# A change to a kernel

A Trainium2 kernel in raw Bass. Each change is traced through the code before it is run; then its result is given, and at the end why.

## The inputs

From the reference program:

~~~python
D_MODEL = 1024
BATCH = 1
SEQ = 512
DEPTH = 1
DEC_BATCH = 1
DEC_SEQ = 1024
PAST_LEN = 128
D_RNN = 1280
N_LRU_BLOCKS = 8
LRU_BLOCK = D_RNN // N_LRU_BLOCKS
LRU_C = 8.0
LRU_CONV_W = 4
LRU_CONV_PAD = (2, 1)
HEAD_DIM = 128
N_HEADS = D_MODEL // HEAD_DIM
N_KV_HEADS = 2
GROUP = N_HEADS // N_KV_HEADS
WINDOW = 128
BLOCK = 128
N_BUCKETS = 32
MAX_DISTANCE = 128
Q_DIM = N_HEADS * HEAD_DIM
KV_DIM = N_KV_HEADS * HEAD_DIM
D_FF = 3 * D_MODEL
FFN_CONV_W = 3
FFN_CONV_PAD = (1, 1)
ALPHA = (2.0 * DEPTH) ** 0.25
BETA = (8.0 * DEPTH) ** -0.25
LN_EPS = 1e-5
NEG_INF = -1e30
SPLIT_SIZES = (D_RNN, D_RNN, Q_DIM, KV_DIM, KV_DIM, D_MODEL, D_MODEL)
SPLIT_IDX = tuple(sum(SPLIT_SIZES[:i + 1]) for i in range(len(SPLIT_SIZES) - 1))
D_IN = sum(SPLIT_SIZES)
V_OFF = 2 * D_RNN + Q_DIM + KV_DIM
kernel_name = "hybrid_rglru_swa_encoder"
~~~

The reference program's inputs, by name, type and shape:

~~~text
x_prompt: float32 [1, 512, 1024]
x_sample: float32 [1, 1024, 1024]
rel_table: float32 [32, 8]
w_in: float32 [1, 1024, 6144]
b_in: float32 [1, 6144]
w_lru_conv: float32 [1, 4, 1280]
b_lru_conv: float32 [1, 1280]
w_rg_a: float32 [1, 2, 8, 160, 160]
b_rg_a: float32 [1, 2, 8, 160]
w_rg_x: float32 [1, 2, 8, 160, 160]
b_rg_x: float32 [1, 2, 8, 160]
lru_lambda: float32 [1, 2, 1280]
w_lru_out: float32 [1, 1280, 1024]
attn_sink: float32 [1, 8]
w_attn_out: float32 [1, 1024, 1024]
w_o: float32 [1, 1024, 1024]
b_o: float32 [1, 1024]
ln1_g: float32 [1, 1024]
ln1_b: float32 [1, 1024]
w_up: float32 [1, 1024, 6144]
b_up: float32 [1, 6144]
w_ffn_conv: float32 [1, 3, 6144]
b_ffn_conv: float32 [1, 6144]
w_down: float32 [1, 3072, 1024]
b_down: float32 [1, 1024]
ln2_g: float32 [1, 1024]
ln2_b: float32 [1, 1024]
~~~

## The kernel

This version passes the check below. Parts that the changes do not touch are left out, as marked.

~~~python
import math
from contextlib import ExitStack, contextmanager
import numpy as np
import concourse.bass as bass
from concourse import mybir
F32 = mybir.dt.float32
F32R = mybir.dt.float32r
ALU = mybir.AluOpType
ACT = mybir.ActivationFunctionType
P = 128
D_MODEL = 1024
KD = D_MODEL // P
# ... lines 13 to 15 left out
REST = BLOCK_CH - P
HALF = P // REST
# ... lines 18 to 20 left out
GROUP = HEADS // KV
D_FF = 3 * D_MODEL
FT = D_FF // P
FG = 4
NG = FT // FG
CH = 512
SLAB = RT * P
GATEW = BLOCK_CH * 4
BAND = 3 * P
# ... lines 30 to 32 left out
EPS = 1e-5
NEG = -1e30
SEQS = (1024, 512)
NAMES = ("x_sample", "x_prompt")
TMAX = max(SEQS)
# ... lines 38 to 46 left out
EARLY = 4
# ... lines 48 to 63 left out
SLOT = UP_SLOT + DOWN_SLOT
# ... lines 65 to 90 left out
def build(nc, A, out):
    ctx = ExitStack()
    with ctx:
# ... lines 94 to 106 left out
        small = place("small", [P, 240])
        raw = [place(f"raw{i}", [P, SLAB]) for i in range(2)]
# ... lines 109 to 112 left out
        gs = place("gs", [96, GATEW], F32R)
# ... lines 114 to 130 left out
        X = [wide, narrow]
# ... lines 132 to 138 left out
        sig = [place(f"sig{i}", [P, TMAX]) for i in range(4)]
# ... lines 140 to 142 left out
        sig_rest = place("sig_rest", [P, TMAX])
# ... lines 144 to 160 left out
        bias = place("bias", [P, GROUP, BAND])
# ... lines 162 to 180 left out
        acc = place("acc", [P, TMAX // P, D_MODEL])
        at_h = spot[0]
        HH = place("HH", [P, FG, TMAX], F32R)
        HL = place("HL", [P, FG, TMAX], F32R)
        at_v = spot[0]
        v_raw = place("v_raw", [P, TMAX + 2])
# ... lines 187 to 192 stand in the diff
        part(at_v)
        g2 = place("g2", [P, D_MODEL])
        part(at_v + 2 * TMAX * 4)
        b2 = place("b2", [P, D_MODEL])
        part(at_h + 3 * TMAX * 4)
        g1_row = place("g1_row", [P, D_MODEL])
# ... lines 199 to 212 left out
        ps = ctx.enter_context(nc.psum_tensor("ps", [P, 8, CH], F32))
# ... lines 214 to 223 left out
        z_dram = [scratch(f"z_dram{q}", (KD, P, T)) for q, T in enumerate(SEQS)]
        def sem(name):
            return ctx.enter_context(nc.semaphore(name))
        class PerSeq:
            every = []
            def __init__(self, name):
                self.sem = sem(name)
# ... lines 231 to 236 stand in the diff
        w_saved = [sem(f"w_saved{i}") for i in range(5)]
        wo_saved = sem("wo_saved")
        gs_saved = sem("gs_saved")
        w_landed = [sem(f"w_landed{i}") for i in range(13)]
        split_done = sem("split_done")
        pool_step = sem("pool_step")
        slab_done = sem("slab_done")
        consts_in = sem("consts_in")
        consts_ready = sem("consts_ready")
        rel_mm = sem("rel_mm")
        rel_evac = sem("rel_evac")
        rel_stored = sem("rel_stored")
        exp_lam = sem("exp_lam")
        dve_step = sem("dve_step")
        act_step = sem("act_step")
        phase_end = sem("phase_end")
        x_landed = [sem(f"x_landed{i}") for i in range(KD // 2)]
# ... lines 254 to 275 stand in the diff
        qkv_split = PerSeq("qkv_split")
        bias_in = PerSeq("bias_in")
# ... lines 278 to 297 left out
        prod_taken = PerSeq("prod_taken")
        mix_split = PerSeq("mix_split")
# ... lines 300 to 311 left out
        up_evac = PerSeq("up_evac")
        conv_done = PerSeq("conv_done")
        gelu_done = PerSeq("gelu_done")
        h_split = PerSeq("h_split")
# ... lines 316 to 322 stand in the diff
        def ln_stat(t):
            return small[:, sm + 8 * t:sm + 8 * t + 8]
# ... lines 325 to 327 left out
        class Order:
            def __init__(self, eng, s):
                self.eng, self.sem, self.count, self.turns = eng, s, 0, 0
            def __call__(self, ins):
                self.count += 1
                ins.then_inc(self.sem, 1)
                self.eng.wait_ge(self.sem, self.turns + self.count)
            @contextmanager
            def loop(self, n, per):
                before = self.count
                with self.eng.Fori(0, n) as i:
# ... lines 339 to 342 left out
                self.count = before + n * per
        def end_phase(eng, number, wait=True):
# ... lines 345 to 357 stand in the diff
            return 2 * T <= TMAX
        def side(buf, jj, T):
            at = (jj % 2) * T if is_short(T) else 0
            return buf[:, at:at + T]
        def side_user(h, jj, T):
            back = 2 if is_short(T) else 1
            k = HALF * h + jj - back
            return None if k < 0 else 5 * (k // HALF) + k % HALF
        REST_TILE = HALF
# ... lines 367 to 378 left out
        def feature_tile(h, jj):
            return BLOCKS + h if jj == REST_TILE else HALF * h + jj
        def behind_gates(h, jj):
            at = slab_at[("gates", h, jj)] + 1
            out = []
            while at < len(order_lru) and order_lru[at][0] != "gates":
                out.append(order_lru[at])
# ... lines 386 to 402 stand in the diff
        def square(d, T):
            if is_short(T):
                return sq[:, d * T:(d + 1) * T]
            return (sq, sig_rest)[d][:, 0:T]
        def store_y(eng, q, T, h, jj):
            tile, number = feature_tile(h, jj), 5 * h + jj
            eng.wait_ge(y_ready[q], number + 2)
            eng.dma_start(yh_dram[q][tile, :, :], tau[number % 2][1][:, 0:T]).then_inc(y_stored[q], 16)
            eng.dma_start(yl_dram[q][tile, :, :], tau[number % 2][0][:, 0:T]).then_inc(y_stored[q], 16)
        with nc.Block() as block:
            @block.sync
            def _(sp):
                def load(s, slot, src, width=D_MODEL):
                    sp.wait_ge(split_done, s + 1)
                    sp.dma_start(raw[slot][:, 0:width], src).then_inc(raw_in[slot], 16)
                def save(s, slot, width=D_MODEL):
                    sp.wait_ge(split_done, s + 3)
                    sp.dma_start(w_split[s, :, :, 0:width], slabs[0][slot][:, :, 0:width].bitcast(F32)).then_inc(
                        w_saved[slot] if slot < 5 else wo_saved, 16)
                def fetch(free, s, slot, width=D_MODEL):
                    sp.wait_ge(slab_done, free)
# ... lines 424 to 432 stand in the diff
                    if jj:
                        store_y(sp, q, T, h, jj - 1)
                T = SEQS[0]
                width_of = [GATEW if e[0] == "gates" else D_MODEL for e in order_lru]
                for n, (kind, h, jj) in enumerate(order_lru):
                    if kind == "gates":
                        load(n, n % 2, A["w_gate"][HALF * h + jj, :, :], GATEW)
                        sp.dma_start(gs_raw[:, :], A["w_gate_rest"][HALF * h + jj, :, :]).then_inc(stack_in, 16)
                    else:
                        load(n, n % 2, A["w_" + kind][feature_tile(h, jj), :, :])
                    if n >= 2:
                        save(n - 2, n % 2, width_of[n - 2])
                        if order_lru[n - 2][0] == "gates":
                            blk = HALF * order_lru[n - 2][1] + order_lru[n - 2][2]
                            sp.dma_start(gs_dram[blk, :, :], gs[:, :].bitcast(F32)).then_inc(gs_saved, 16)
# ... lines 448 to 450 left out
                def two_at_a_time(phase, array, width, width_ahead):
                    s0 = first_slab(0, phase)
                    for k in range(2):
                        load(s0 + k, k, array[k, :, :], width)
                        save(s0 + k - 2, k, width_ahead)
                        if phase == "attn" and order_lru[s0 + k - 2][0] == "gates":
                            sp.dma_start(gs_dram[blk, :, :], gs[:, :].bitcast(F32)).then_inc(gs_saved, 16)
# ... lines 458 to 525 left out
            def _(pool):
# ... lines 527 to 546 left out
                if True:
# ... lines 548 to 567 left out
                    for k in range(KD):
# ... lines 569 to 577 left out
                        pool.tensor_tensor(tail, raw[k % 2][:, 0:D_MODEL], head.bitcast(F32), ALU.subtract).then_inc(split_done, 1)
                        pool.wait_ge(split_done, s0 + k + 3)
                    s0 = first_slab(q, "mlp")
                    def split_mlp(s, n, landed, free, saves):
# ... lines 582 to 586 left out
                        pool.sem_inc(split_begun, 1)
                        order(pool.tensor_scalar(half(0, slot, 0)[:, 0:D_MODEL], raw[n % 2][:, 0:D_MODEL], 1.0, 1.0, ALU.mult, ALU.mult))
                        pool.tensor_tensor(half(0, slot, 1)[:, 0:D_MODEL], raw[n % 2][:, 0:D_MODEL],
                                           half(0, slot, 0)[:, 0:D_MODEL].bitcast(F32), ALU.subtract).then_inc(split_done, 1)
# ... lines 591 to 600 left out
                    with order.loop(NG - 1, 12) as i:
                        for n in range(12):
                            s = s0 + 12 + 12 * i + n
                            split_mlp(s, n, 16 * ((s0 + 12) // 2 + 6 * i + n // 2 + 1), s + 3 - slot_user(n),
                                      use(0, "mlp", n, i + 1) - 1)
                q, T = 1, SEQS[1]
                for k in range(KD):
                    x_q, head, tail = (z[:, k, 0:T] for z in (x_in[q], *X[q]))
# ... lines 609 to 614 stand in the diff
                def bank(group, c):
                    return ps[:, 2 * group + c, :]
                def product(group, T, nk, lhs, rhs, ready=None):
                    last = None
                    for k in range(nk):
                        if ready:
                            ready(k)
                        for n, (wl, xl) in enumerate(((0, 0), (0, 1), (1, 0))):
                            for c in chunks(T):
                                last = nc.tensor.matmul(bank(group, c), lhs(wl, k), rhs(xl, k, c),
# ... lines 625 to 633 left out
                def x_rhs(t, k, c):
                    return X[q][t][:, k, c * CH:(c + 1) * CH]
                def project(group, T, phase, n, nk=KD, rhs=x_rhs, ready=None, g=0):
# ... lines 637 to 644 stand in the diff
                            nc.tensor.matmul(ps[:, hd, :], rel_tab[:, hd * P:(hd + 1) * P], onehot[:, :],
                                             start=True, stop=True).then_inc(rel_mm, 1)
                        pe.wait_ge(rel_evac, HEADS)
                    s0 = first_slab(q, "lru")
                    def proj(e, ready=None):
                        p, n = proj_at[e], slab_at[e]
                        pe.wait_ge(proj_evac[q], p + 1)
                        project(p % 2, T, "lru", n, ready=ready)
                    def gates(h, jj):
                        n = slab_at[("gates", h, jj)]
                        blk = HALF * h + jj
                        slab_in(q, "lru", n)
                        if q:
                            pe.wait_ge(stack_in, 16 * (BLOCKS + blk + 1))
# ... lines 659 to 674 stand in the diff
                        if e[0] == "gates":
                            gates(e[1], e[2])
                        elif e == order_lru[0]:
                            proj(e, lambda k: pe.wait_ge(x_split, KD * q + k + 1))
                        else:
                            proj(e)
                    for m in range(EARLY):
# ... lines 682 to 690 stand in the diff
                    for kv in range(KV):
                        for n in range(EARLY if kv == 0 else 0, 6):
                            g = 6 * kv + n
# ... lines 694 to 707 left out
                        for t in range(nb):
                            last = nc.tensor.transpose(ps[:, 4 + t // 4, (t % 4) * P:(t % 4 + 1) * P],
                                                       qkv[(6 * kv + 5) % 2][:, t * P:(t + 1) * P], ident[:, :])
                        last.then_inc(v_turned[q], 1)
                        pe.wait_ge(qkv_split[q], 5 * (kv + 1))
                        pe.wait_ge(v_split[q], kv + 1)
                        def scores(n, heads):
                            lo, hi = max(0, n - 1), min(nb, n + 2)
                            blk = kv * nb + n
                            for hd in heads:
                                if GROUP * blk + hd >= 2:
                                    pe.wait_ge(scores_out[q], GROUP * blk + hd - 1)
                                for i, (a, b) in enumerate(((QH, KH), (QH, KL), (QL, KH))):
                                    last = nc.tensor.matmul(ps[:, hd % 2, 0:(hi - lo) * P], a[:, hd, n * P:(n + 1) * P],
                                                            b[:, lo * P:hi * P], start=(i == 0), stop=(i == 2))
                                last.then_inc(scores_full[q], 1)
                        def mixture_gates(n, side):
# ... lines 725 to 732 left out
                            for k in range(KD):
                                for i, (wl, xl) in enumerate(((0, 0), (0, 1), (1, 0))):
                                    last = nc.tensor.matmul(ps[:, 2 + side, :],
# ... lines 736 to 740 left out
                        def turn(n):
# ... lines 742 to 745 left out
                            for i in range(hi - lo):
                                if n:
                                    pe.wait_ge(pt_split[q], before)
                                for hd in range(GROUP):
                                    last = nc.tensor.transpose(ps[:, 4 + i, hd * P:(hd + 1) * P],
                                                               probs[blk % 2][:, hd, i * P:(i + 1) * P], ident[:, :])
                                last.then_inc(probs_turned[q], 1)
                        def mix_values(n):
# ... lines 754 to 758 left out
                            for i in range(hi - lo):
                                pe.wait_ge(pt_split[q], before + i + 1)
                                for j, (a, b) in enumerate(((VH, PTH), (VH, PTL), (VL, PTH))):
                                    last = nc.tensor.matmul(ps[:, 7, :], a[:, lo + i, :], b[:, i, :],
# ... lines 763 to 841 left out
                    def up_half(n, side):
# ... lines 843 to 846 left out
                        for k in range(KD):
# ... lines 848 to 852 left out
                            for i, (wl, xl) in enumerate(((0, 0), (0, 1), (1, 0))):
                                last = nc.tensor.matmul(dst, half(q, SLOT[n], wl)[:, k * P:(k + 1) * P],
# ... lines 855 to 857 left out
                    def down_part(g, tt, kk):
# ... lines 859 to 861 left out
                        for n, (wl, xl) in enumerate(((0, 0), (0, 1), (1, 0))):
                            for f in range(2):
                                last = nc.tensor.matmul(ps[:, 2 * pair + f, :], (HH, HL)[xl][:, kk, tt * P:(tt + 1) * P],
# ... lines 865 to 867 left out
                    def down(g, first):
                        for kk in range(FG):
                            for tt in range(first):
# ... lines 871 to 875 left out
                                last = down_part(g, tt, kk)
                                if tt == nt - 1:
                                    last.then_inc(slab_done, 1)
                                elif kk == FG - 1:
                                    last.then_inc(down_full[q], 1)
                        for tt in range(first, nt):
                            if tt >= 4:
                                pe.wait_ge(down_added[q], nt * g + tt - 2)
                            elif tt >= 2:
                                pe.wait_ge(up_evac[q], 8 * g + 7 + tt)
                            for kk in range(FG):
                                last = down_part(g, tt, kk)
                                if tt == nt - 1:
                                    last.then_inc(slab_done, 1)
                                elif kk == FG - 1:
                                    last.then_inc(down_full[q], 1)
# ... lines 892 to 904 left out
                    for n in range(2 * FG):
                        up(NG - 1, n)
                    down(NG - 1, nt // 4 + 1)
                    if q + 1 < len(SEQS):
                        q += 1
                        for n in range(AHEAD):
                            pe.wait_ge(down_added[q - 1], nt * NG + n)
# ... lines 912 to 924 stand in the diff
                                      A[f"xT{q}"][2 * i:2 * i + 2, :, :].rearrange("k p t -> p k t")).then_inc(x_landed[i], 16)
                def head_of_x(q, k):
                    act.wait_ge(x_landed[k // 2], 16 * (q + 1))
                    A1(X[q][0][:, k, 0:SEQS[q]], x_in[q][:, k, 0:SEQS[q]], ACT.Copy).then_inc(x_head_done, 1)
                act.dma_start(cols[:, :], A["cols"]).then_inc(consts_in, 16)
                act.dma_start(ident[:, :], A["ident"]).then_inc(consts_in, 16)
# ... lines 931 to 940 stand in the diff
                        for hd in range(HEADS):
                            act.wait_ge(rel_mm, hd + 1)
                            A1(rel_row[:, hd, :], ps[:, hd, :], ACT.Copy).then_inc(rel_evac, 1)
# ... lines 944 to 946 left out
                        A1(lam_t[1], lam_t[0], ACT.Exp, scale=-1.0).then_inc(exp_lam, 1)
                        for k in range(KD):
# ... lines 949 to 955 stand in the diff
                        A1(dst, psum(n % 2, T), func, bias=b).then_inc(proj_evac[q], 1)
                    def take_channels(h, jj):
                        e, k = ("u", h, jj), HALF * h + jj
                        tile, number = feature_tile(h, jj), channel_at[(h, jj)]
                        if number:
                            act.wait_ge(raw_read[q], number)
                        take_projection(e, u_raw[:, 2:T + 2], ACT.Identity, col("b_u", tile))
                        act.wait_ge(proj_evac[q], proj_at[e] + 3)
                        if jj == REST_TILE:
                            if h:
                                act.wait_ge(input_gated[q], 5)
                        elif k >= 2:
                            act.wait_ge(input_gated[q], 5 * ((k - 2) // HALF) + (k - 2) % HALF + 1)
                        A1((ur if jj == REST_TILE else u[jj % 2])[:, 0:T], u_raw[:, 0:T], ACT.Identity, scale=col("conv_w", tile),
                           bias=col("conv_b", tile)).then_inc(conv_begun[q], 1)
                    def take_gelu(h, jj):
                        last = 5 * (h - 1) + HALF if jj == REST_TILE else side_user(h, jj, T)
                        if last is not None and last >= 0:
                            act.wait_ge(y_ready[q], last + 2)
# ... lines 975 to 978 left out
                    def decays(h, jj, r):
                        n, tile = 5 * h + jj, feature_tile(h, jj)
                        for d in range(2):
                            act.wait_ge(y_stored[q], 32 * n)
                            A1(tau[n % 2][d][:, 0:T], r[d], ACT.Tanh, scale=decay_n[:, bass.ds(d * RT + tile, 1)]).then_inc(decay_done[q], 1)
                        for d in range(2):
                            act.wait_ge(decay_done[q], 6 * n + d + 1)
                            A1(r[d], r[d], ACT.Exp, scale=decay_p[:, bass.ds(d * RT + tile, 1)]).then_inc(decay_done[q], 1)
                        for d in range(2):
                            act.wait_ge(decay_done[q], 6 * n + d + 3)
                            if d and jj < REST_TILE and not is_short(T):
                                act.wait_ge(rest_moved[q], 64 * (HALF * h + jj + 2))
                            A1(square(d, T), r[d], ACT.Square).then_inc(decay_done[q], 1)
                    def roots(h, jj):
                        n = 5 * h + jj
                        for d in range(2):
                            act.wait_ge(q_ready[q], 2 * n + d + 1)
# ... lines 996 to 1003 stand in the diff
                        for jj in range(HALF):
                            blk = HALF * h + jj
                            last = side_user(h, jj, T)
                            for m in range(4):
# ... lines 1008 to 1018 stand in the diff
                            decays(h, jj, [side(r, jj, T) for r in sig[0:2]])
                            if jj == HALF - 1:
                                store_y(act, q, T, h, jj - 1)
                            if h and jj == 0:
                                store_y(act, q, T, 0, REST_TILE)
                            roots(h, jj)
                            if jj < HALF - 1:
                                for e in behind_gates(h, jj):
                                    take(*e)
                        take("g", h, HALF - 1)
                        act.wait_ge(rest_moved[q], 64 * (HALF * h + HALF + 1))
# ... lines 1030 to 1033 left out
                        store_y(act, q, T, h, HALF - 1)
                        if h == 0:
                            take("u", 1, 1)
                            stack_rests(act, q, T, 1, 0)
# ... lines 1038 to 1043 stand in the diff
                    def mix_gate(m, slab, src):
                        act.wait_ge(slab_done, slab + 3)
                        if m >= 2:
                            act.wait_ge(mix_stored[m % 2][q], 16 * (m // 2))
                        A1(mix_out[m % 2][:, 0:T], src, ACT.Identity, bias=col("b_mix", m)).then_inc(mix_taken[q], 1)
# ... lines 1049 to 1051 left out
                    for kv in range(KV):
# ... lines 1053 to 1056 left out
                        for n in range(6):
                            g = 6 * kv + n
                            act.wait_ge(slab_done, s0 + KV_AT[kv] + n + 3)
                            group = n if g < EARLY else g % 2
# ... lines 1061 to 1065 left out
                            if n < GROUP:
                                A1(qkv[g % 2][:, 0:T], psum(group, T), ACT.Identity, scale=SCALE,
                                   bias=q_bias[:, GROUP * kv + n:GROUP * kv + n + 1]).then_inc(qkv_evac[q], 1)
                            else:
                                A1(qkv[g % 2][:, 0:T], psum(group, T), ACT.Identity,
                                   bias=col("b_qkv", 8 + 2 * (n - GROUP) + kv)).then_inc(qkv_evac[q], 1)
# ... lines 1072 to 1076 left out
                        def exps(n):
                            lo, hi = max(0, n - 1), min(nb, n + 2)
                            blk = kv * nb + n
                            stat = small[:, sm + 24 * (blk % 2):sm + 24 * (blk % 2) + 24]
                            act.wait_ge(shift_ready[q], blk + 1)
                            for hd in range(GROUP):
                                A1(probs[blk % 2][:, hd, 0:(hi - lo) * P], probs[blk % 2][:, hd, 0:(hi - lo) * P], ACT.Exp,
                                   bias=stat[:, 4 + hd:5 + hd], accum_out=stat[:, 8 + hd:9 + hd]).then_inc(act_step, 1)
# ... lines 1085 to 1172 left out
                    def normalise_token_tile(tt):
                        stat = ln_stat(tt % 4)
                        act.wait_ge(norm_ready[q], tt + 1)
                        A1(acc[:, tt, :], acc[:, tt, :], ACT.Identity, scale=stat[:, 3:4],
                           bias=stat[:, 4:5]).then_inc(normed[q], 1)
                    def take_back(half):
                        for k in range(KD):
# ... lines 1180 to 1183 left out
                            A1(x1[g % 2][:, 0:TH], ps[:, 4 + 2 * half + k % 2, 0:TH], ACT.Identity, scale=col("ln1_g", k),
                               bias=col("ln1_b", k)).then_inc(x1_made[q], 1)
                    for tt in range(nt):
# ... lines 1187 to 1191 left out
                        A1(ln_stat(tt % 4)[:, 2:3], ln_stat(tt % 4)[:, 1:2], ACT.Sqrt).then_inc(std_ready[q], 1)
# ... lines 1193 to 1199 left out
                    act.wait_ge(pads_clear[q], 6)
                    with act.Fori(0, NG) as g:
                        for n in range(FG):
                            for k, dst in enumerate((v_raw, g_raw)):
                                act.wait_ge(slab_done, s0 + 12 * g + 2 * n + k + 3)
                                act.wait_ge(conv_done[q], 2 * FG * g + 2 * n + k + 1)
                                A1(dst[:, 1:T + 1], psum(k, T), ACT.Identity,
                                   bias=col("b_up", FT * k + FG * g + n)).then_inc(up_evac[q], 1)
                            act.wait_ge(conv_done[q], 2 * FG * g + 2 * n + 4)
                            A1(g_conv[:, 0:T], g_conv[:, 0:T], ACT.Gelu_apprx_tanh).then_inc(gelu_done[q], 1)
                    act.dma_start(g2[:, :], A["ln2_g"].partition_broadcast(P)).then_inc(affine_in[q], 16)
                    if q + 1 < len(SEQS):
                        load_x(q + 1)
                    act.wait_ge(h_split[q], FG * NG)
                    act.dma_start(b2[:, :], A["ln2_b"].partition_broadcast(P)).then_inc(affine_in[q], 16)
                    if q + 1 < len(SEQS):
                        for k in range(KD):
# ... lines 1217 to 1237 stand in the diff
                V = nc.vector
                def psum(group, T):
                    return ps[:, 2 * group:2 * group + T // CH, :].rearrange("p a b -> p (a b)")
                def tell(ins, s, value):
                    ins.then_inc(s, 1)
                    dve.wait_ge(s, value)
                def log_sigmoid_of_lambda():
# ... lines 1245 to 1257 left out
                    order(V.scalar_tensor_tensor(out=t0, in0=t0, scalar=1.0, in1=s, op0=ALU.add, op1=ALU.mult))
                    order(V.tensor_scalar(t0, t0, -2.0, None, ALU.mult))
                    order(V.scalar_tensor_tensor(out=t0, in0=lam, scalar=0.0, in1=t0, op0=ALU.min, op1=ALU.add))
                    order(V.tensor_scalar(decay_p, t0, 8.0, None, ALU.mult))
                    order(V.tensor_scalar(decay_n, t0, -8.0, None, ALU.mult))
                def tail_of_x(q, k):
                    dve.wait_ge(x_head_done, KD * q + k + 1)
# ... lines 1265 to 1277 stand in the diff
                            tail_of_x(0, k)
                    s0 = first_slab(q, "lru")
                    tell(V.memset(u_raw[:, 0:2], 0.0), pads_clear[q], 1)
                    tell(V.memset(u_raw[:, T + 2:T + 4], 0.0), pads_clear[q], 2)
                    def convolve(h, jj):
                        number, tile = channel_at[(h, jj)], feature_tile(h, jj)
                        dst = ur if jj == REST_TILE else u[jj % 2]
                        dve.wait_ge(conv_begun[q], number + 1)
                        for k in range(1, 4):
                            ins = V.scalar_tensor_tensor(out=dst[:, 0:T], in0=u_raw[:, k:k + T], scalar=col("conv_w", RT * k + tile),
# ... lines 1288 to 1297 left out
                    def decay_steps(h, jj, r, i, chan):
# ... lines 1299 to 1301 left out
                        for d in range(2):
                            dve.wait_ge(decay_done[q], 6 * n + 5 + d)
# ... lines 1304 to 1306 left out
                    def recur(h, jj, r, i, gate):
                        n = 5 * h + jj
                        tau_j = [t[:, 0:T] for t in tau[n % 2]]
                        for d in range(2):
                            dve.wait_ge(root_done[q], 2 * n + d + 1)
# ... lines 1312 to 1315 left out
                        dve.wait_ge(proj_evac[q], proj_at[("g", h, jj)] + 3)
                        order(V.tensor_tensor(tau_j[0], tau_j[0], gate, ALU.mult))
                        dve.wait_ge(y_stored[q], 32 * (n + 1))
# ... lines 1319 to 1326 left out
                    for h in range(2):
                        for jj in range(HALF):
                            blk = HALF * h + jj
# ... lines 1330 to 1336 stand in the diff
                            if jj < HALF - 1 and blk + 2 < BLOCKS:
                                convolve((blk + 2) // HALF, (blk + 2) % HALF)
                        dve.wait_ge(rest_moved[q], 64 * (HALF * h + HALF + 1))
# ... lines 1340 to 1343 left out
                            split_channels(1, REST_TILE)
                        recur(h, REST_TILE, r_i[0:2], r_i[2:4], gelu_gr[:, 0:T])
# ... lines 1346 to 1351 stand in the diff
                            g = 6 * kv + n
                            hd, tl = (QH[:, n, 0:T], QL[:, n, 0:T]) if n < GROUP else (KH[:, 0:T], KL[:, 0:T])
# ... lines 1354 to 1357 left out
                            tell(V.tensor_tensor(tl, qkv[g % 2][:, 0:T], hd.bitcast(F32), ALU.subtract),
# ... lines 1359 to 1365 left out
                        def shift(n):
# ... lines 1367 to 1370 left out
                            stat = small[:, sm + 24 * (blk % 2):sm + 24 * (blk % 2) + 24]
# ... lines 1372 to 1383 left out
                        def normalise(n):
# ... lines 1385 to 1387 left out
                            stat = small[:, sm + 24 * (blk % 2):sm + 24 * (blk % 2) + 24]
# ... lines 1389 to 1437 left out
                    def statistics(src, stat, stats6, announce, value):
                        for half in range(2):
                            order(V.bn_stats(stats6[:, 6 * half:6 * half + 6], src[:, CH * half:CH * (half + 1)]))
                        order(V.bn_aggr(stat[:, 0:2], stats6))
                        tell(V.tensor_scalar(stat[:, 1:2], stat[:, 1:2], EPS, None, ALU.add), announce, value)
# ... lines 1443 to 1446 left out
                    stats6 = small[:, sm + 48:sm + 60]
# ... lines 1448 to 1495 left out
                    def pair(g, n):
                        for k, (src, dst) in enumerate(((v_raw, v_conv), (g_raw, g_conv))):
                            tile = FT * k + FG * g + n
                            dve.wait_ge(up_evac[q], 2 * FG * g + 2 * n + k + 3)
# ... lines 1500 to 1503 left out
                            tell(V.scalar_tensor_tensor(out=dst[:, 0:T], in0=src[:, 2:T + 2], scalar=col("fconv_w", 4 * FT + tile),
                                                        in1=dst[:, 0:T], op0=ALU.mult, op1=ALU.add),
                                 conv_done[q], 2 * FG * g + 2 * n + k + 3)
                        dve.wait_ge(gelu_done[q], FG * g + n + 1)
                        order(V.tensor_tensor(v_conv[:, 0:T], v_conv[:, 0:T], g_conv[:, 0:T], ALU.mult))
                        if n == 0:
                            dve.wait_ge(slab_done, s0 + 12 * g + 2)
# ... lines 1511 to 1522 stand in the diff
                        order(V.scalar_tensor_tensor(out=acc[:, tt, :], in0=acc[:, tt, :], scalar=ALPHA, in1=g1_row[:, :],
                                                     op0=ALU.mult, op1=ALU.mult))
                        order(V.tensor_tensor(acc[:, tt, :], acc[:, tt, :], down_row[:, :], ALU.add))
# ... lines 1526 to 1538 left out
                    with order.loop(NG - 2, FG * 6) as i:
                        for n in range(FG):
                            pair(i + 1, n)
                        for tt in range(nt):
                            add_down(i + 1, tt)
                    for n in range(FG):
                        pair(NG - 1, n)
# ... lines 1546 to 1560 stand in the diff
    return blocks // nb * pt_before(nb, nb) + pt_before(blocks % nb, nb)
def bucket_onehot():
    rel = np.arange(RELW) - 255
# ... lines 1564 to 1636 left out
~~~

## The check

Each version is built for the chip and then run in the instruction-level simulator with its race detector on. The run must end, and the outputs must be finite and agree with the reference within bounds. A version can fail by a data race, a semaphore race, a deadlock, NaN or inf, wrong values, a read of memory that it has not written, or a refusal by the build. The simulator fills memory that was never written with NaN and refuses most reads of bytes that still belong to an earlier tile.

## Change 1, to the kernel above

~~~diff
--- before.py
+++ after.py
@@ -187,6 +187,8 @@
         g_raw = place("g_raw", [P, TMAX + 2])
         v_conv = place("v_conv", [P, TMAX])
         g_conv = place("g_conv", [P, TMAX])
+        squares = g_conv
+        eps = small[:, 112:113]
         for i in range(2, 5):
             W.append(place(f"W{i}", [P, 2, D_MODEL], F32R))
         W += lanes
@@ -231,6 +233,8 @@
                 PerSeq.every.append(self.sem)
             def __getitem__(self, q):
                 return self.sem
+        def of_each(name):
+            return [sem(f"{name}_{q}") for q in range(len(SEQS))]
         raw_in = [sem(f"raw_in{i}") for i in range(2)]
         stack_in = sem("stack_in")
         split_begun = sem("split_begun")
@@ -254,22 +258,22 @@
         x_head_done = sem("x_head_done")
         x_split = sem("x_split")
         cleared = sem("cleared")
-        pads_clear = PerSeq("pads_clear")
-        proj_evac = PerSeq("proj_evac")
-        gate_full = PerSeq("gate_full")
-        gate_evac = PerSeq("gate_evac")
-        raw_read = PerSeq("raw_read")
-        u_split = PerSeq("u_split")
-        stack_moved = PerSeq("stack_moved")
-        rest_moved = PerSeq("rest_moved")
-        conv_begun = PerSeq("conv_begun")
-        input_gated = PerSeq("input_gated")
-        decay_done = PerSeq("decay_done")
-        q_ready = PerSeq("q_ready")
-        root_done = PerSeq("root_done")
-        scan_done = PerSeq("scan_done")
-        y_ready = PerSeq("y_ready")
-        y_stored = PerSeq("y_stored")
+        pads_clear = of_each("pads_clear")
+        proj_evac = of_each("proj_evac")
+        gate_full = of_each("gate_full")
+        gate_evac = of_each("gate_evac")
+        raw_read = of_each("raw_read")
+        u_split = of_each("u_split")
+        stack_moved = of_each("stack_moved")
+        rest_moved = of_each("rest_moved")
+        conv_begun = of_each("conv_begun")
+        input_gated = of_each("input_gated")
+        decay_done = of_each("decay_done")
+        q_ready = of_each("q_ready")
+        root_done = of_each("root_done")
+        scan_done = of_each("scan_done")
+        y_ready = of_each("y_ready")
+        y_stored = of_each("y_stored")
         mix_taken = PerSeq("mix_taken")
         mix_stored = [PerSeq(f"mix_stored{i}") for i in range(2)]
         qkv_evac = PerSeq("qkv_evac")
@@ -316,7 +320,7 @@
         down_full = PerSeq("down_full")
         down_added = PerSeq("down_added")
         affine_in = PerSeq("affine_in")
-        var2 = PerSeq("var2")
+        mean2 = PerSeq("mean2")
         std2 = PerSeq("std2")
         out_ready = PerSeq("out_ready")
         out_stored = [sem(f"out_stored{i}") for i in range(2)]
@@ -345,13 +349,6 @@
             eng.drain().then_inc(phase_end, 1)
             if wait:
                 eng.wait_ge(phase_end, 3 * number)
-        def between(eng, q, clears):
-            if clears:
-                for s in PerSeq.every:
-                    eng.sem_clear(s)
-                eng.sem_inc(cleared, 1)
-            eng.wait_ge(cleared, q)
-            eng.drain()
         def chunks(T):
             return range(T // CH)
         def is_short(T):
@@ -386,17 +383,21 @@
                 at += 1
             return out
         phases = ["lru", "attn", "mlp"]
-        def stored_early(q):
-            return sum(T // P - 2 for T in SEQS[:q + 1])
+        def out_before(q):
+            return sum(T // P // 2 for T in SEQS[:q])
         def end_of(q, phase):
             return q * len(phases) + phases.index(phase) + 1
+        def gate_banks(T):
+            return 4 if is_short(T) else 2
+        def gate_bank(i, T):
+            return 4 + i % 4 if is_short(T) else 4 + 2 * (i % 2)
         def stack_rests(eng, q, T, h, jj):
             eng.wait_ge(u_split[q], channel_at[(h, REST_TILE)] + 1)
             rows = slice(REST * jj, REST * (jj + 1))
             for n, src in enumerate((ur_head, ur_tail, ur_head)):
                 eng.dma_start(u_stack[REST * n:REST * (n + 1), 0:T].bitcast(F32), src[rows, 0:T].bitcast(F32)).then_inc(stack_moved[q], 16)
         def move_rest_gates(eng, q, T, h, jj):
-            eng.wait_ge(gate_evac[q], 5 * (HALF * h + jj + 1) + 2)
+            eng.wait_ge(gate_evac[q], 5 * (HALF * h + jj + 1) + gate_banks(T))
             for m in range(4):
                 eng.dma_start(sigr[m][REST * jj:REST * (jj + 1), 0:T],
                               sig_rest[REST * m:REST * (m + 1), 0:T]).then_inc(rest_moved[q], 16)
@@ -424,9 +425,6 @@
                     sp.dma_start(slabs[1][slot][:, :, 0:width].bitcast(F32), w_split[s, :, :, 0:width]).then_inc(w_landed[slot], 16)
                 def moves_of_block(q, T, h, jj):
                     if jj == 0:
-                        if q and h == 0:
-                            sp.wait_ge(cleared, q)
-                            sp.drain()
                         sp.wait_ge(y_ready[q], 5 * h + 1)
                     move_rest_gates(sp, q, T, h, jj)
                     stack_rests(sp, q, T, h, jj + 1)
@@ -609,6 +607,10 @@
                     pool.wait_ge(x_head_done, KD * q + k + 1)
                     pool.tensor_tensor(tail, x_q, head.bitcast(F32), ALU.subtract).then_inc(x_split, 1)
                     pool.wait_ge(x_split, KD * q + k + 1)
+                pool.wait_ge(phase_end, 3 * end_of(0, "mlp"))
+                for s in PerSeq.every:
+                    pool.sem_clear(s)
+                pool.sem_inc(cleared, 1)
             @block.tensor
             def _(pe):
                 pe.sem_inc(slab_done, 2)
@@ -637,8 +639,6 @@
                     slab_in(q, phase, n, g)
                     product(group, T, nk, slab_lhs(slot_of(q, phase, n)), rhs, ready).then_inc(slab_done, 1)
                 for q, T in enumerate(SEQS):
-                    if q:
-                        between(pe, q, False)
                     if q == 0:
                         pe.wait_ge(consts_in, 64)
                         for hd in range(HEADS):
@@ -659,16 +659,16 @@
                         pe.wait_ge(u_split[q], channel_at[(h, jj)] + 1)
                         pe.wait_ge(stack_moved[q], 48 * (blk + 1))
                         for m in range(5):
-                            group = 2 + (5 * blk + m) % 2
+                            first = gate_bank(5 * blk + m, T)
                             pe.wait_ge(gate_evac[q], 5 * blk + m + 1)
                             w = [half(q, slot_of(q, "lru", n), t) for t in range(2)]
                             ut = (u_head, u_tail)
                             for i, (wl, xl) in enumerate(((0, 0), (0, 1), (1, 0))):
                                 for c in chunks(T):
-                                    nc.tensor.matmul(bank(group, c), w[wl][:, m * P:(m + 1) * P],
+                                    nc.tensor.matmul(ps[:, first + c, :], w[wl][:, m * P:(m + 1) * P],
                                                      ut[xl][:, c * CH:(c + 1) * CH], start=(i == 0), stop=False)
                             for c in chunks(T):
-                                last = nc.tensor.matmul(bank(group, c), gs[:, m * P:(m + 1) * P],
+                                last = nc.tensor.matmul(ps[:, first + c, :], gs[:, m * P:(m + 1) * P],
                                                         u_stack[:, c * CH:(c + 1) * CH], start=False, stop=True)
                             last.then_inc(gate_full[q] if m < 4 else slab_done, 1)
                     for e in order_lru[AHEAD if q else 0:]:
@@ -682,9 +682,11 @@
                         if m < 2:
                             pe.wait_ge(proj_evac[q], 20 + m + 1)
                         else:
-                            pe.wait_ge(gate_evac[q], 40 + m - 2 + 1)
+                            pe.wait_ge(gate_evac[q], 41 if m == 2 else 40 + gate_banks(T) - 1 if is_short(T) else 42)
                         project(m, T, "attn", m)
                     end_phase(pe, end_of(q, "lru"))
+                    if q:
+                        pe.wait_ge(cleared, 1)
                     s0 = first_slab(q, "attn")
                     nb = T // P
                     per_block = 2 // len(chunks(T))
@@ -912,13 +914,16 @@
                             project(n, SEQS[q], "lru", n,
                                     ready=lambda k: pe.wait_ge(x_split, KD * q + k + 1))
                         q -= 1
-                    end_phase(pe, end_of(q, "mlp"))
+                    end_phase(pe, end_of(q, "mlp"), wait=False)
             @block.scalar
             def _(act):
                 order = Order(act, act_step)
                 A1 = nc.scalar.activation
                 def psum(group, T):
                     return ps[:, 2 * group:2 * group + T // CH, :].rearrange("p a b -> p (a b)")
+                def gate_psum(i, T):
+                    first = gate_bank(i, T)
+                    return ps[:, first:first + T // CH, :].rearrange("p a b -> p (a b)")
                 def load_x(q):
                     for i in range(KD // 2):
                         act.dma_start(x_in[q][:, 2 * i:2 * i + 2, 0:SEQS[q]],
@@ -931,10 +936,7 @@
                 act.dma_start(onehot[:, :], A["onehot"]).then_inc(consts_in, 16)
                 act.dma_start(rel_tab[:, :], A["rel_tab"]).then_inc(consts_in, 16)
                 for q, T in enumerate(SEQS):
-                    if q:
-                        between(act, q, True)
-                    for s, n in ((proj_evac, 2), (gate_evac, 2), (rest_moved, 64), (y_stored, 32),
-                                 (up_evac, 2)):
+                    for s, n in ((proj_evac, 2), (gate_evac, gate_banks(T)), (rest_moved, 64), (y_stored, 32)):
                         act.sem_inc(s[q], n)
                     if q == 0:
                         load_x(0)
@@ -949,7 +951,6 @@
                             head_of_x(0, k)
                         act.wait_ge(rel_stored, 16)
                     s0 = first_slab(q, "lru")
-                    act.wait_ge(pads_clear[q], 2)
                     def take_projection(e, dst, func, b):
                         n = proj_at[e]
                         act.wait_ge(slab_done, s0 + slab_at[e] + 3)
@@ -996,8 +997,6 @@
                             A1(tau[n % 2][d][:, 0:T], tau[n % 2][d][:, 0:T], ACT.Sqrt).then_inc(root_done[q], 1)
                     take("u", 0, REST_TILE)
                     take("u", 0, 0)
-                    if q:
-                        act.wait_ge(out_stored[1], 16 * 2 * q)
                     stack_rests(act, q, T, 0, 0)
                     take("u", 0, 1)
                     for h in range(2):
@@ -1008,11 +1007,11 @@
                                 act.wait_ge(gate_full[q], 4 * blk + m + 1)
                                 if last is not None:
                                     act.wait_ge(scan_done[q], 2 * last + 4)
-                                A1(side(sig[m], jj, T), psum(2 + (5 * blk + m) % 2, T), ACT.Sigmoid,
+                                A1(side(sig[m], jj, T), gate_psum(5 * blk + m, T), ACT.Sigmoid,
                                    bias=col("b_gate", 8 * m + blk)).then_inc(gate_evac[q], 1)
                             act.wait_ge(slab_done, s0 + slab_at[("gates", h, jj)] + 3)
                             act.wait_ge(rest_moved[q], 64 * (blk + 1))
-                            A1(sig_rest[:, 0:T], psum(2 + (5 * blk + 4) % 2, T), ACT.Sigmoid,
+                            A1(sig_rest[:, 0:T], gate_psum(5 * blk + 4, T), ACT.Sigmoid,
                                bias=col("b_gate_rest", blk)).then_inc(gate_evac[q], 1)
                             if jj == HALF - 1:
                                 move_rest_gates(act, q, T, h, jj)
@@ -1038,6 +1037,9 @@
                     store_y(act, q, T, 1, REST_TILE)
                     act.wait_ge(y_stored[q], 32 * (RT + 1))
                     end_phase(act, end_of(q, "lru"))
+                    if q:
+                        act.wait_ge(cleared, 1)
+                    act.sem_inc(up_evac[q], 2)
                     s0 = first_slab(q, "attn")
                     nb = T // P
                     per_block = 2 // len(chunks(T))
@@ -1217,21 +1219,22 @@
                             head_of_x(q + 1, k)
                     def store_out(tt):
                         act.wait_ge(out_ready[q], tt + 1)
-                        act.dma_start(out[q][tt * P:(tt + 1) * P, :], acc[:, tt, :]).then_inc(out_stored[tt >= nt - 2], 16)
+                        act.dma_start(out[q][tt * P:(tt + 1) * P, :], raw[tt % 2][:, 0:D_MODEL]).then_inc(out_stored[tt % 2], 16)
                     for tt in range(nt):
                         stat = small[:, sm + 8 * (tt % 2):sm + 8 * (tt % 2) + 8]
-                        act.wait_ge(var2[q], tt + 1)
-                        A1(stat[:, 2:3], stat[:, 1:2], ACT.Sqrt).then_inc(std2[q], 1)
+                        act.wait_ge(mean2[q], tt + 1)
+                        order(A1(squares[:, :], acc[:, tt, :], ACT.Square, bias=stat[:, 1:2], accum_out=stat[:, 4:5]))
+                        A1(stat[:, 2:3], stat[:, 4:5], ACT.Sqrt, scale=1.0 / D_MODEL, bias=eps).then_inc(std2[q], 1)
                         if tt:
                             store_out(tt - 1)
                     store_out(nt - 1)
-                    act.wait_ge(out_stored[0], 16 * (stored_early(q)))
+                    if q + 1 == len(SEQS):
+                        for k in range(2):
+                            act.wait_ge(out_stored[k], 16 * (out_before(q) + nt // 2))
                     if q == 0:
                         for slot in range(2, 5):
                             act.wait_ge(w_saved[slot], 16 * TOTAL[0][slot])
-                    if q + 1 == len(SEQS):
-                        act.wait_ge(out_stored[1], 16 * 2 * (q + 1))
-                    end_phase(act, end_of(q, "mlp"))
+                    end_phase(act, end_of(q, "mlp"), wait=False)
             @block.vector
             def _(dve):
                 order = Order(dve, dve_step)
@@ -1265,13 +1268,11 @@
                     tell(V.tensor_tensor(X[q][1][:, k, 0:SEQS[q]], x_in[q][:, k, 0:SEQS[q]], X[q][0][:, k, 0:SEQS[q]].bitcast(F32),
                                          ALU.subtract), x_split, KD * q + k + 1)
                 for q, T in enumerate(SEQS):
-                    if q:
-                        between(dve, q, False)
-                    for s, n in ((scan_done, 2), (y_ready, 1), (prod_taken, 2), (mix_split, 2),
-                                 (conv_done, 2), (down_added, 1)):
+                    for s, n in ((scan_done, 2), (y_ready, 1)):
                         dve.sem_inc(s[q], n)
                     if q == 0:
                         dve.wait_ge(consts_in, 64)
+                        order(V.memset(eps, EPS))
                         log_sigmoid_of_lambda()
                         order(V.tensor_scalar(q_bias, cols[:, COLS["b_qkv"]:COLS["b_qkv"] + HEADS], SCALE, None, ALU.mult))
                         for k in range(KD):
@@ -1330,7 +1331,7 @@
                             if blk < BLOCKS - 1:
                                 dve.wait_ge(slab_done, s0 + slab_at[("gates", h, jj)] + 3)
                                 split_channels((blk + 1) // HALF, (blk + 1) % HALF)
-                            dve.wait_ge(gate_evac[q], 5 * blk + 4 + 2)
+                            dve.wait_ge(gate_evac[q], 5 * blk + 5 + gate_banks(T) - 1)
                             r_i = [side(z, jj, T) for z in sig]
                             decay_steps(h, jj, r_i[0:2], r_i[2:4], u[jj % 2])
                             recur(h, jj, r_i[0:2], r_i[2:4], side(gelu_g, jj, T))
@@ -1346,6 +1347,10 @@
                         if h == 0:
                             convolve(1, 1)
                     end_phase(dve, end_of(q, "lru"))
+                    if q:
+                        dve.wait_ge(cleared, 1)
+                    for s, n in ((prod_taken, 2), (mix_split, 2), (conv_done, 2), (down_added, 1)):
+                        dve.sem_inc(s[q], n)
                     nb = T // P
                     for kv in range(KV):
                         for n in range(5):
@@ -1511,12 +1516,14 @@
                         order(V.tensor_copy(HH[:, n, 0:T], v_conv[:, 0:T]))
                         tell(V.tensor_tensor(HL[:, n, 0:T], v_conv[:, 0:T], HH[:, n, 0:T].bitcast(F32), ALU.subtract),
                              h_split[q], FG * g + n + 1)
-                    def add_down(g, tt):
-                        bank = 2 * ((tt + 2) % 4)
+                    def wait_down(g, tt):
                         if tt < nt - 1:
                             dve.wait_ge(down_full[q], (nt - 1) * g + tt + 1)
                         else:
                             dve.wait_ge(slab_done, s0 + 12 * g + 14)
+                    def add_down(g, tt):
+                        bank = 2 * ((tt + 2) % 4)
+                        wait_down(g, tt)
                         tell(V.tensor_tensor(acc[:, tt, :], ps[:, bank:bank + 2, :].rearrange("p a b -> p (a b)"), acc[:, tt, :], ALU.add),
                              down_added[q], nt * g + tt + 2)
                     def start_sum(tt):
@@ -1546,15 +1553,20 @@
                     dve.wait_ge(affine_in[q], 32)
                     for tt in range(nt):
                         stat = small[:, sm + 8 * (tt % 2):sm + 8 * (tt % 2) + 8]
-                        row = acc[:, tt, :]
-                        add_down(NG - 1, tt)
-                        statistics(row, stat, stats6, var2[q], tt + 1)
-                        order(V.scalar_tensor_tensor(out=row, in0=row, scalar=stat[:, 0:1], in1=g2[:, :], op0=ALU.subtract, op1=ALU.mult))
+                        row = raw[tt % 2][:, 0:D_MODEL]
+                        bank = 2 * ((tt + 2) % 4)
+                        wait_down(NG - 1, tt)
+                        tell(V.tensor_tensor_reduce(out=acc[:, tt, :], in0=ps[:, bank:bank + 2, :].rearrange("p a b -> p (a b)"),
+                                                    in1=acc[:, tt, :], scale=1.0, scalar=0.0, op0=ALU.add, op1=ALU.add,
+                                                    accum_out=stat[:, 0:1]), down_added[q], nt * (NG - 1) + tt + 2)
+                        tell(V.tensor_scalar(stat[:, 1:2], stat[:, 0:1], -1.0 / D_MODEL, None, ALU.mult), mean2[q], tt + 1)
+                        dve.wait_ge(out_stored[tt % 2], 16 * (out_before(q) + tt // 2))
+                        order(V.scalar_tensor_tensor(out=row, in0=acc[:, tt, :], scalar=stat[:, 1:2], in1=g2[:, :], op0=ALU.add, op1=ALU.mult))
                         dve.wait_ge(std2[q], tt + 1)
                         order(V.reciprocal(stat[:, 3:4], stat[:, 2:3]))
                         tell(V.scalar_tensor_tensor(out=row, in0=row, scalar=stat[:, 3:4], in1=b2[:, :], op0=ALU.mult, op1=ALU.add),
                              out_ready[q], tt + 1)
-                    end_phase(dve, end_of(q, "mlp"))
+                    end_phase(dve, end_of(q, "mlp"), wait=False)
 def pt_before(n, nb):
     return sum(min(nb, i + 2) - max(0, i - 1) for i in range(n))
 def pt_count(blocks, nb):
~~~

### Trace

1. The diff, hunk by hunk.
 - New names: `squares = g_conv`, `eps = small[:, 112:113]`.
 - `of_each` gives one semaphore per sequence, and sixteen LRU semaphores move to it.
 - `var2` becomes `mean2`. `between` goes. `out_before`, `gate_banks` and `gate_bank` arrive, and the `move_rest_gates` wait uses `gate_banks(T)`.
 - SP loses its `cleared` wait and drain.
 - Pool now clears `PerSeq.every` after `phase_end` 9 and increments `cleared`.
 - PE loses `between`. Its gate matmuls go to `ps[:, first + c, :]`, the early attention waits change, it waits `cleared` after the LRU phase, and its mlp end no longer waits.
 - ACT gets `gate_psum` and moves the `up_evac` credit. It loses `act.wait_ge(pads_clear[q], 2)` and the `out_stored` wait before `stack_rests`, stores out from `raw`, and uses Square plus Sqrt statistics.
 - DVE moves credits past `cleared`, writes `eps`, splits off `wait_down`, and runs the last tile through `tensor_tensor_reduce` into `raw`.

2. Buffer places. `v_raw` and `g_raw` take 4104 bytes each, then `v_conv` and `g_conv` take 4096 each. So, if `place` packs without gaps, `g_conv` starts at `at_v` + 12304. `b2` starts at `at_v` + 8192 and ends at `at_v` + 12288. Does `squares` overwrite `b2` or `g2`? It starts past the end of `b2`, and `g2` lies lower still. No overlap. Whether column 112 of `small` is otherwise used depends on `sm`, which is left out.

3. Gate banks. For T=1024, `4 + 2*(i%2)` gives banks 4-5 and 6-7, as groups 2 and 3 did, with credit 2. For T=512, `4 + i % 4` rotates through banks 4, 5, 6, 7 with credit 4. PE waits `gate_evac >= i + 1`:
 - at i=0 the credit 4 satisfies 1;
 - at i=4 it needs 5, meaning gate 0 is evacuated, which is the same bank 4;
 - at i=39 it needs 40, meaning 36 evacuations, so gate 35 in bank 7 is out.
 The rotation is sound.

4. Early attention projections. For T=512, m=2 writes bank 4, last held by gate 36. The wait of 41 minus credit 4 is 37 evacuations, so gate 36 is out. m=3 writes bank 6, last held by gate 38; 43 minus 4 is 39 evacuations. For T=1024 the waits 41 and 42 minus 2 give 39 and 40, covering gates 38 and 39. DVE's wait `5 * blk + 5 + gate_banks(T) - 1` covers four gates: 5blk+6 with credit 2, 5blk+8 with credit 4. Both mean 5blk+4 evacuations. These close.

5. Clearing by Pool. Can `phase_end` reach 9 before all three engines finish mlp 0? PE, ACT and DVE each add one per phase, and mlp ends no longer wait. A second increment from one engine requires its LRU phase of q=1 to finish. That needs DVE's `u_split`, ACT's evacuations and PE's gates, each issued after that engine's mlp 0 increment. So 9 means all three. PE, ACT and DVE wait `cleared` before q=1 touches shared semaphores, and their moved credits follow that wait. Their LRU semaphores are per sequence, so nothing is lost there. SP no longer waits `cleared`. Its attention code is left out, so whether it reaches a shared semaphore early cannot be settled here.

6. Final layer norm. DVE accumulates the row sum, `mean2` carries the negated mean in `stat[:, 1:2]`, and ACT squares `acc + bias` with `accum_out`, ordered by `order`, before Sqrt with scale 1/1024 and `eps`. DVE then forms (acc − mean)·g2, times reciprocal of std, plus b2. The arithmetic agrees. `out_before(1)` is 4. For q=1, tt=0 the wait is 64, meaning all four q=0 stores on that parity; for tt=3 it is 16·5. `raw` was last read by Pool's splits, whose slabs PE consumed before the final `slab_done` or `down_full` that DVE awaits. Square reads `acc` while DVE reads it too, and the two reads do not conflict. Closed.

7. The removed `act.wait_ge(pads_clear[q], 2)`. DVE writes the pads: `tell(V.memset(u_raw[:, 0:2], 0.0), pads_clear[q], 1)`, after the `tail_of_x` loop. ACT's first channel, `take("u", 0, REST_TILE)`, writes `u_raw[:, 2:T + 2]` and then reads `u_raw[:, 0:T]`, columns 0 and 1 included. Does another wait carry the memset to ACT?
 - `raw_read` is guarded by `if number:`, and number is 0 for the first channel.
 - `take_projection` waits `slab_done`, from PE.
 - `proj_evac[q]` is ACT's own increment.
 - For REST_TILE with h=0 there is no `input_gated` wait.

8. Following the `slab_done` edge for q=0: PE's first projection waits `x_split` up to `KD * q + k + 1` = 8. DVE's eighth `tail_of_x` raises it, and the memset is issued after that on the same queue. So PE's wait covers the work before the memset, not the memset itself. PE's other waits concern the constants, slabs and ACT evacuation. `rel_stored` and `x_landed` come from DMAs. DVE's next handshake, `convolve`, waits `conv_begun`, which ACT raises after its read; that edge points the wrong way. No printed path orders the memset before the read.

9. The same for q=1: PE has already projected ahead during mlp 0. ACT leaves its loop after `out_ready` of the last tile, which DVE increments before its phase end and before the memset. The mlp end now has `wait=False` and `between` is gone, so ACT can start its first channel beside the memset. The read is again unordered. Later channels are covered, since `raw_read` increments follow the memset in DVE's order.

10. In time, at q=0, the memset is short and the matmuls long, so the pad is likely zero when read and NaN is unlikely to come first. The values may well be right. The detector, however, looks for an ordering edge, and the Trainium skill's overview states that engines run in parallel and synchronize only through semaphores.

11. Weighing: the unordered access of `u_raw[:, 0:2]` by DVE's memset and ACT's scaled read exists on every schedule and arises in the first channel of q=0, ahead of the possible SP question on cleared semaphores, which rests on unseen lines. The forecast is a data race on the pad columns of `u_raw`.

Verdict before the run: it fails with a data race (chance of passing: 12 in 100).

### Result

The version failed with a data race.

~~~text
RaceCondition: Single-core race (core 0)
READ(u_raw_68) without proper synchronization with prior op WRITE(u_raw_68) which is DVE instruction #31, but this READ is only synchronized with DVE instructions through #30.
Prior Instruction I-15305 : DVE Memset wait:S[x_split]>=8 out=[dt.float32@u_raw_68_set:[[1028, 128], [1, 2]]] mode=Const constant=0  update:S[pads_clear_0]++1
Current Instruction I-12992 : ACT Activation wait:S[proj_evac_0]>=3 out=[dt.float32@ur_85_set:[[1024, 128], [1, 1024]]] in=[dt.float32@u_raw_68_set:[[1028, 128], [1, 1024]], dt.float32@cols_49_set+28:[[422, 128], [1, 1]], dt.float32@cols_49_set+38:[[422, 128], [1, 1]], 0] func=ActivationFunctionType.Identity  update:S[conv_begun_0]++1
~~~

## Trying a fix

Step 7 names the fault: DVE instruction #31, the Memset of `u_raw` announced on `pads_clear_0`, is unordered before ACT's read, synchronized only through #30. The deleted `act.wait_ge(pads_clear[q], 2)` must return, inside the loop, to cover both sequences and both pads.

~~~diff
--- before.py
+++ after.py
@@ -952,4 +952,5 @@
                         act.wait_ge(rel_stored, 16)
                     s0 = first_slab(q, "lru")
+                    act.wait_ge(pads_clear[q], 2)
                     def take_projection(e, dst, func, b):
                         n = proj_at[e]
~~~

DVE raises the sequence's own `pads_clear` to 2 before it needs any LRU result from ACT, so the wait orders both memsets before the first scaled read and adds no cycle. The later count of 6 is unchanged. What remains is the risk that this race hid another: SP no longer waits for `cleared`, and its attention lines are left out. A semaphore race there is possible, but a pass is more likely. Chance of passing: 77 in 100.

The patched version failed with a data race.

~~~text
RaceCondition: Single-core race (core 0)
READ(sig1_75) without proper synchronization with prior op WRITE(sig1_75) which is Activation instruction #659, but this READ is only synchronized with Activation instructions through #658.
Prior Instruction I-14251 : ACT Activation wait:S[gate_full_1]>=2 out=[dt.float32@sig1_75_set:[[1024, 128], [1, 512]]] in=[dt.float32@ps_set+2560:[[4096, 128], [1, 512]], dt.float32@cols_49_set+98:[[422, 128], [1, 1]], 1, 0] func=ActivationFunctionType.Sigmoid  update:S[gate_evac_1]++1
Current Instruction I-14262 : ACT Activation wait:S[y_stored_1]>=0 out=[dt.float32@tau01_79_set:[[1024, 128], [1, 512]]] in=[dt.float32@sig1_75_set:[[1024, 128], [1, 512]], 0, dt.float32@small_51_set+30:[[240, 128], [1, 1]], 0] func=ActivationFunctionType.Tanh  update:S[decay_done_1]++1
~~~

### A second try, on top of the first

The first fault is gone: the run now reaches the LRU phase of the second sequence, where another fault that it hid shows. ACT #659 is the Sigmoid after `gate_full_1>=2`, so gate 1 of block 0, read from bank 5 into `sig1`. The first Tanh that reads it is covered only through #658, gate 0. ACT waits `slab_done` for gate 4, whose matmul waits `gate_evac` 5. With credit 2 that meant three evacuations, so `sig[0]` and `sig[1]` were covered by way of PE. `gate_banks(T)` makes the credit 4 for T=512, and 5 now means one. A repair can give ACT its own count, 5 * blk + 2 plus the credit, before `decays`. The rest tile reads `sigr` behind `rest_moved`, whose moves already wait for all five gates.

~~~diff
--- before.py
+++ after.py
@@ -1017,4 +1017,5 @@
                             if jj == HALF - 1:
                                 move_rest_gates(act, q, T, h, jj)
+                            act.wait_ge(gate_evac[q], 5 * blk + 2 + gate_banks(T))
                             decays(h, jj, [side(r, jj, T) for r in sig[0:2]])
                             if jj == HALF - 1:
~~~

By that point ACT has issued 5 * blk + 5 evacuations, so the count is always reached and no deadlock can follow. It names gates 0 and 1 of the block, the two tiles that Tanh and Exp read; DVE already has its own wait for all four. For T=1024 the line is redundant. The remaining risk is a further hidden fault, chiefly SP beside the cleared semaphores in attention, where lines are left out. Chance of passing: 77 in 100.

The patched version passed the check.

The pass confirms both waits together: each of the two races went once its wait was in. The patched version was not run on a chip. The patch cures both faults and keeps the four-bank rotation. The second wait is more than needed at T=1024, and at `jj == HALF - 1`, where `move_rest_gates` already waits on ACT for all five gates. The concern about SP beside `cleared` was a guess at left-out lines; the check found nothing there.

## Why change 1 failed

The Trainium skill's overview gives the deciding rule: engines are ordered only through semaphores, and unsynced access is a real hazard. In the kernel before the change, ACT's own wait for both pads protected the first read.

The second race follows another rule. A same-engine read after a write needs an edge too, by a wait or an explicit drain; the Trainium skill's Vector engine page reports stale reads, with no semaphore between, for a ScalarE accumulator output used as the next operand. Before the change that edge came by way of PE, as a side effect of waiting for a free bank. A larger credit weakens every wait on that semaphore whose count is not raised with it, and every order that came through such a wait.

A chip is exposed to the first race too, though the memset would likely finish in time. In the second, three Sigmoids and one Tanh stand between the write of `sig1` and its read, unlike the next-operand case above, so a stale read is less likely there. Neither was run on a chip.

The trace in hindsight. The forecast was right for the first fault. Step 7 decided it by listing ACT's waits before the first read, and step 8 by showing that `x_split` 8 covers the work before the memset; the first message confirms both.

Step 1 is false in "runs the last tile through `tensor_tensor_reduce` into `raw`": the loop `for tt in range(nt)` does it for all tiles of group NG-1, and the output is `acc[:, tt, :]`; `raw` receives the normalised row afterwards.

Step 2's offsets assume that `place` packs without gaps, and `sm` is left out. Step 5 left the SP question open; the patched version changes no SP line and passed, so the check found no fault there. Steps 3 and 4 hold for the banks but did not check ACT's own reads of what it had evacuated, and the second run failed there, in block 0 of the second sequence; by the same count the order was missing in every block with `jj < HALF - 1` at T=512. Step 9's race at q=1 was not run alone; the restored wait stands inside the loop and covers it as well.

To carry over. When a change deletes a wait on an initialisation semaphore, list every remaining wait of the first reader and check that some edge starts at the initialising write or at a later instruction of the same engine whose completion implies it, not at the instruction issued just before it. When a change raises a credit, recount every order that came through the waits on that semaphore, an engine's reads of its own writes included.
